# A change to a kernel

A Trainium2 kernel in Tile for eight cores. Each change is traced through the code before it is run; then its result is given, and at the end why.

## The inputs

From the reference program:

~~~python
D_MODEL = 2048
BATCH = 1
SEQ = 256
DEPTH = 1
D_MIX = D_MODEL
RET_HEADS = 4
RET_DK = 256
RET_DV = 256
RET_CHUNK = 128
ROPE_BASE = 10000.0
NSA_HEADS = 8
NSA_KV_GROUPS = 2
NSA_HPG = NSA_HEADS // NSA_KV_GROUPS
NSA_DH = 128
CMP_LEN = 32
CMP_STRIDE = 16
SEL_LEN = 64
SEL_TOPK = 16
SEL_Q_BLOCK = 64
WIN = 512
WIN_Q_BLOCK = 128
N_BRANCH = 3
REL_BUCKETS = 32
REL_MAX_DIST = 128
D_FF = 5632
EPS = 1e-6
NEG = -1e30
FORCE = 1e4
RET_W = RET_HEADS * RET_DV
NSA_W = NSA_HEADS * NSA_DH
KV_W = NSA_KV_GROUPS * NSA_DH
IN_SPLITS = [RET_HEADS * RET_DK, RET_HEADS * RET_DK, RET_W, RET_W, NSA_W,
             KV_W, KV_W, KV_W, KV_W, KV_W, KV_W, NSA_HEADS * N_BRANCH]
D_IN = sum(IN_SPLITS)
kernel_name = "hymba_retnet_nsa_macaron_block"
_drawn_inputs = setup_float32
def setup_float32(seed: int = 0) -> dict:
    key = jax.random.key(0)
    ks = jax.random.split(key, 24)
    f32 = jnp.float32
    def nrm(k, shape, scale):
        return jax.random.normal(k, shape, f32) * scale
    def gain(k, shape):
        return 1.0 + 0.05 * jax.random.normal(k, shape, f32)
    L, dh = CMP_LEN, NSA_DH
    return {
        "x": nrm(ks[0], (BATCH, SEQ, D_MODEL), 1.0),
        "ffn1_norm": gain(ks[1], (DEPTH, D_MODEL)),
        "ffn1_w1": nrm(ks[2], (DEPTH, D_MODEL, D_FF), D_MODEL ** -0.5),
        "ffn1_w3": nrm(ks[3], (DEPTH, D_MODEL, D_FF), D_MODEL ** -0.5),
        "ffn1_w2": nrm(ks[4], (DEPTH, D_FF, D_MODEL), D_FF ** -0.5),
        "mix_norm": gain(ks[5], (DEPTH, D_MODEL)),
        "w_in": nrm(ks[6], (DEPTH, D_MODEL, D_IN), D_MODEL ** -0.5),
        "ret_gn_gain": gain(ks[7], (DEPTH, RET_W)),
        "cmp_pe_k": nrm(ks[8], (DEPTH, L, dh), 0.1),
        "cmp_w1_k": nrm(ks[9], (DEPTH, L, dh, dh), (L * dh) ** -0.5),
        "cmp_w2_k": nrm(ks[10], (DEPTH, dh, dh), dh ** -0.5),
        "cmp_pe_v": nrm(ks[11], (DEPTH, L, dh), 0.1),
        "cmp_w1_v": nrm(ks[12], (DEPTH, L, dh, dh), (L * dh) ** -0.5),
        "cmp_w2_v": nrm(ks[13], (DEPTH, dh, dh), dh ** -0.5),
        "w_out": nrm(ks[14], (DEPTH, D_MIX, D_MODEL), D_MIX ** -0.5),
        "ffn2_norm": gain(ks[15], (DEPTH, D_MODEL)),
        "ffn2_w1": nrm(ks[16], (DEPTH, D_MODEL, D_FF), D_MODEL ** -0.5),
        "ffn2_w3": nrm(ks[17], (DEPTH, D_MODEL, D_FF), D_MODEL ** -0.5),
        "ffn2_w2": nrm(ks[18], (DEPTH, D_FF, D_MODEL), D_FF ** -0.5),
        "rel_bias": nrm(ks[19], (NSA_HEADS, REL_BUCKETS), 0.5),
        "final_norm": gain(ks[20], (D_MODEL,)),
    }
def setup_float32(seed=0):
    import zlib
    import numpy as np
    out = dict(_drawn_inputs(seed))
    spreads = {}
    factors = {'ret_gn_gain': 3.027, 'cmp_pe_k': 31.297, 'cmp_pe_v': 3.189, 'ffn2_norm': 3.023}
    for name, (base, spread) in spreads.items():
        noise = np.random.default_rng([zlib.crc32(name.encode()), seed]).standard_normal(out[name].shape)
        drawn = base * np.exp(spread * noise) if base else spread * noise
        out[name] = __import__('jax').numpy.asarray(drawn.astype(out[name].dtype))
    for name, factor in factors.items():
        out[name] = (out[name] * factor).astype(out[name].dtype)
    return out
def setup_inputs():
    return {k: jnp.asarray(v).astype(jnp.bfloat16) for k, v in setup_float32(0).items()}
~~~

## The kernel

This version passes the check below. Parts that the changes do not touch are left out, as marked.

~~~python
import numpy as np
import concourse.bass as bass
from concourse import mybir
BF = mybir.dt.bfloat16
F32 = mybir.dt.float32
I32 = mybir.dt.int32
ACT = mybir.ActivationFunctionType
OP = mybir.AluOpType
AX = mybir.AxisListType
AXES = ("core_a", "core_b", "hbm")
ALL = [list(range(8))]
EPS = 1e-6
NEG = -1e30
def input_shard_spec():
    col = (None, None, AXES)
    row = (None, AXES, None)
    return {
        "ffn1_w1": col, "ffn1_w3": col, "ffn1_w2": row,
        "ffn2_w1": col, "ffn2_w3": col, "ffn2_w2": row,
    }
def _bf16(a):
    import ml_dtypes
    return np.asarray(a, dtype=np.float32).astype(ml_dtypes.bfloat16)
def _bucket(n):
    n = np.maximum(n, 0)
    nf = np.maximum(n, 1).astype(np.float32)
    large = 16 + (np.log(nf / np.float32(16)) / np.float32(np.log(8.0)) * np.float32(16)).astype(np.int32)
    return np.where(n < 16, n, np.minimum(large, 31))
def _constants():
# ... lines 30 to 44 left out
    for j in range(384):
# ... lines 46 to 48 left out
        if rel >= 0:
            oh[int(_bucket(np.array(rel))), j] = 1
        else:
            oh[32, j] = 1
    c["oh"] = _bf16(oh)
    c["fold"] = (np.arange(128)[:, None] % 16 == np.arange(128)[None, :] // 8).astype(np.float32)
    c["rowv"] = (np.arange(128) >= 31).astype(np.float32)[:, None]
    return c
FB = [(0, 128), (128, 128), (256, 128), (384, 64), (448, 128), (576, 128)]
W1O = [0, 128, 256, 384, 1152, 1280]
W3O = [768, 896, 1024, 448, 512, 640]
def kernel(tc, ins, outs):
    nc = tc.nc
    E = mybir.EngineType
    with tc.manual_schedule():
        _kernel(tc, ins, outs)
def _kernel(tc, ins, outs):
    nc = tc.nc
    V, S, G, T, Y = nc.vector, nc.scalar, nc.gpsimd, nc.tensor, nc.sync
    dr = {n: nc.inline_tensor(a, name="k_" + n) for n, a in _constants().items()}
    pid = nc.partition_id()
    why = "partition_id is in range(8)"
    h4 = nc.s_assert_within(pid >> 1, 0, 3, skip_runtime_bounds_check_because=why)
    g2 = nc.s_assert_within(pid >> 2, 0, 1, skip_runtime_bounds_check_because=why)
# ... lines 73 to 76 left out
    def load(out, in_, depth=None):
        depth = depth0[0] if depth is None else depth
        i = Y.dma_start(out=out, in_=in_)
        if depth and len(bulk) >= depth:
            tc.add_manual_dep(i.ins, bulk[-depth].ins.name, sync_dep, reason="bulk depth")
        bulk.append(i)
    with tc.sbuf_pool(name="wt", bufs=1) as wp, tc.sbuf_pool(name="sb", bufs=1) as sb, \
            tc.sbuf_pool(name="tmp", bufs=3) as tp, tc.psum_pool(name="ps", bufs=1) as pp, \
            tc.tile_pool(name="dr", bufs=1, space=bass.MemoryType.DRAM) as dp:
        def ps_up(shape, dt=F32, name="up"):
            return pp.tile(shape, dt, tag="up", bufs=4, name=name)
        def ps_pq(shape, name="pq"):
            return pp.tile(shape, F32, tag="pq", bufs=1, name=name)
        def ps_ms(shape, dt=F32, name="ms"):
            return pp.tile(shape, dt, tag="ms", bufs=3, name=name)
        def t1k(shape, dt, name):
            return tp.tile(shape, dt, tag="t1k", bufs=6, name=name)
        def t2k(shape, dt, name):
            return tp.tile(shape, dt, tag="t2k", bufs=2, name=name)
        def sends():
            return [sb.tile([128, 8, 16, 16], BF, tag=f"snd{t}", name=f"snd{t}") for t in range(2)]
        ident = sb.tile([128, 128], BF, name="ident")
        S.dma_start(out=ident[:], in_=dr["ident"][:, :])
        gains = sb.tile([64, 128], BF, name="gains")
        S.dma_start(out=gains[0:16, :], in_=ins["ffn1_norm"][0].rearrange("(k p) -> k p", p=128))
        S.preload_act_table(ACT.Silu)
        xn = [sb.tile([128, 2048], BF, tag=f"xn{t}", name=f"xn{t}") for t in range(2)]
        xg = sb.tile([128, 16, 256], BF, tag="xg", name="xg")
        def load_x(c):
            for t in range(2):
                load(xn[t][:, 1024 * c:1024 * c + 1024], ins["x"][0, 128 * t:128 * t + 128, 1024 * c:1024 * c + 1024])
        load_x(0)
        onesm = sb.tile([128, 128], BF, name="onesm")
# ... lines 110 to 112 left out
        epsc = sb.tile([128, 1], F32, name="epsc")
        V.memset(epsc[:], EPS)
        rbT = sb.tile([33, 2], BF, name="rbT")
        V.memset(rbT[:], NEG)
        G.dma_start(out=rbT[0:32, :], in_=ins["rel_bias"][bass.ds(h4 * 2, 2), :].rearrange("h b -> b h"))
        oh = t1k([33, 384], BF, "oh")
        G.dma_start(out=oh[:], in_=dr["oh"][:, :])
        xrow = wp.tile([16, 2, 2048], BF, tag="wkv", name="xrow")
        w13 = {}
        w2 = {}
        def load_up(f, part, hook={}):
            if part == 0:
                w13[f] = wp.tile([128, 16, 1408], BF, tag="w13", name="w13")
# ... lines 126 to 138 left out
        def load_dn(f):
            w = wp.tile([128, 6, 2048], BF, tag="w2", name="w2")
            w2[f] = w
            for c in range(0, 2048, 1024):
                for j, (o, n) in enumerate(FB):
                    load(w[0:n, j, c:c + 1024], ins[f"{f}_w2"][0, o:o + n, c:c + 1024])
        load_up("ffn1", 0, {4: lambda: load_x(1)})
        load(xrow[:], ins["x"][0].rearrange("(t p) d -> p t d", t=2)[bass.ds(pid * 16, 16), :, :])
        load_up("ffn1", 1)
        load_dn("ffn1")
        G.memset(w2["ffn1"][64:128, 3, :], 0.0)
        cs = sb.tile([128, 3, 256], F32, name="cs")
        dec = sb.tile([128, 2, 128], F32, name="dec")
        rgain = sb.tile([128, 256], BF, name="rgain")
        rowv = sb.tile([128, 1], F32, name="rowv")
        def recv(tag, name, n=256):
            return [sb.tile([128, 8, n], BF, tag=f"{tag}{t}", name=f"{name}{t}") for t in range(2)]
        ra1, ga1, kvr = recv("ra", "ra1"), recv("ga", "ga1"), recv("kvr", "kvr", 192)
        ccs = []
        def send(dst, src, a2a):
            cc, i = ccs[-1]
            sem = cc.sems[i]
            ccs[-1][1] += 1
            if a2a:
                inc = cc.remote_dma_broadcast_einops(dst, src, remote_sem=sem, rearrange="R p S f -> S p R f")
            else:
                inc = cc.remote_dma_broadcast_einops(dst, src, remote_sem=sem, repeat="R p f -> S p R f")
            return lambda: cc.wait_inc(sem, inc, acquire=[dst])
        def rsq(y, x, t):
            yi = y.bitcast(I32)
            V.tensor_scalar(out=yi, in0=x.bitcast(I32), scalar1=1, scalar2=None, op0=OP.logical_shift_right)
            V.tensor_scalar(out=yi, in0=yi, scalar1=-1, scalar2=0x5F3759DF, op0=OP.mult, op1=OP.add)
            for _ in range(3):
                V.tensor_tensor(out=t, in0=y, in1=y, op=OP.mult)
                V.scalar_tensor_tensor(out=t, in0=t, scalar=-0.5, in1=x, op0=OP.mult, op1=OP.mult)
                V.scalar_tensor_tensor(out=y, in0=t, scalar=1.5, in1=y, op0=OP.add, op1=OP.mult)
        def kv3(ap):
            return ap.rearrange("p (k n) -> p k n", k=16)
        def partial(j0s, lhs, rhs, snd):
            nj = len(j0s)
            banks = [ps_up([128, 4, 128], name=f"pd{q}") for q in range(4)]
            def mm(q, js):
                for b in range(4):
                    for j in js:
                        T.matmul(banks[q][:, b, :], lhs(j, 4 * q + b), rhs(j), start=(b == 0 and j == j0s[0]),
                                 stop=(j == j0s[-1]), skip_group_check=True)
            def ev(q):
                o = snd[:, :, 4 * q:4 * q + 4, :].rearrange("p r k n -> p k r n")
                i = banks[q][:].rearrange("p k (r n) -> p k r n", r=8)
                if q % 2 == 0:
                    V.tensor_copy(o, i)
                else:
                    S.activation(o, i, ACT.Copy)
            return mm, ev
        last, fold = [None], [None]
        def reduce_norm(t, rcv, res, half, g0, snd, transpose, newton):
            ps = ps_ms([128, 256])
            for s in range(8):
                last[0] = T.matmul(ps[:], ident[:], rcv[:, s, :], start=(s == 0), stop=(s == 7))
            V.scalar_tensor_tensor(out=res, in0=ps[:], scalar=half, in1=res, op0=OP.mult, op1=OP.add)
            sq = tp.tile([128, 16, 16], BF, tag="sq2", name="sq2", bufs=2)
            S.activation(sq[:], kv3(res), ACT.Square)
            gb_ = gcol[:, g0:g0 + 16].unsqueeze(2).to_broadcast([128, 16, 16])
            if transpose:
                y = tp.tile([128, 2, 16, 8], BF, tag="zf", name="zf", bufs=2)
                V.tensor_tensor(out=y[:].rearrange("p j n c -> p c j n"), in0=kv3(res).rearrange("p (c j) n -> p c j n", j=2),
                                in1=gb_.rearrange("p (c j) n -> p c j n", j=2), op=OP.mult)
            else:
                y = t1k([128, 16, 16], F32, "xgn")
                V.tensor_tensor(out=y[:], in0=kv3(res), in1=gb_, op=OP.mult)
            yield
            N = 1 if transpose else 16
            pst = ps_ms([128, N])
            if transpose:
                for k in range(0, 16, 8):
                    T.matmul(pst[:], sq[:, k:k + 8, :].rearrange("p k n -> p (k n)"), onesm[:, 0:1], start=(k == 0), stop=(k == 8))
                pcol = tp.tile([128, 1], F32, tag="pcol", name="pcol", bufs=2)
                V.tensor_copy(pcol[:], pst[:])
                pt = ps_ms([128, 2, 128], BF)
                for j in range(2):
                    T.transpose(pt[:, j, :], y[:, j].rearrange("p n c -> p (n c)"), ident[:])
                pst = ps_ms([128, 1])
                T.matmul(pst[:], fold[0][:], pcol[:], start=True, stop=True)
            else:
                for k in range(16):
                    T.matmul(pst[:], onesm[:], sq[:, k, :], start=(k == 0), stop=(k == 15))
            ms = tp.tile([128, 3, 16], F32, tag="msv", name="msv", bufs=2)
            if newton:
                V.tensor_scalar(out=ms[:, 0, 0:N], in0=pst[:], scalar1=EPS, scalar2=None, op0=OP.add)
                rsq(ms[:, 1, 0:N], ms[:, 0, 0:N], ms[:, 2, 0:N])
            else:
                S.activation(ms[:, 0, 0:N], pst[:], ACT.Ln, bias=epsc[:, 0:1])
                S.activation(ms[:, 1, 0:N], ms[:, 0, 0:N], ACT.Exp, scale=-0.5)
            if transpose:
                V.tensor_scalar(out=snd, in0=pt[:].rearrange("p j d -> p (j d)"), scalar1=ms[:, 1, 0:1], scalar2=None, op0=OP.mult)
            else:
                V.tensor_tensor(out=kv3(snd), in0=y[:], in1=ms[:, 1, :].unsqueeze(1).to_broadcast([128, 16, 16]), op=OP.mult)
            yield
        with tc.collective(replica_groups=ALL, shared_outs=[a[:] for a in ra1 + ga1 + kvr], sems=15) as cc:
            ccs.append([cc, 0])
            gcol = sb.tile([128, 64], F32, name="gcol")
            def gain_cols(r0, r1):
                psg = ps_ms([128, 64], BF)
                T.transpose(psg[:, 0:r1 - r0], gains[r0:r1, :], ident[r0:r1, r0:r1])
                V.tensor_copy(gcol[:, r0:r1], psg[:, 0:r1 - r0])
            identf = sb.tile([128, 128], F32, name="identf")
            V.tensor_copy(identf[:], ident[:])
            onesf = sb.tile([128, 128], F32, tag="onesf", name="onesf")
            G.memset(onesf[:], 1.0)
            sq = [sb.tile([128, 16, 128], BF, tag="snd1" if t else "snd0", name=f"sq{t}") for t in range(2)]
            def xpose(k0):
                for t in range(2):
                    tok = slice(128 * t, 128 * t + 128)
                    pt = ps_ms([128, 4, 128], BF)
                    for k in range(4):
                        T.transpose(pt[:, k, :], xn[t][:, 128 * (k0 + k):128 * (k0 + k) + 128], ident[:])
                    if t == 0 and k0 == 0:
                        gain_cols(0, 16)
                    if k0 == 4 and t == 1:
                        for k in range(4):
                            S.activation(xg[:, k0 + k, tok], pt[:, k, :], ACT.Copy, scale=gcol[:, k0 + k:k0 + k + 1])
                    else:
                        V.tensor_tensor(out=xg[:, k0:k0 + 4, tok], in0=pt[:],
                                        in1=gcol[:, k0:k0 + 4].unsqueeze(2).to_broadcast([128, 4, 128]), op=OP.mult)
            xpose(0)
            xpose(4)
            ssq = sb.tile([128, 2], F32, name="ssq")
            for t in range(2):
                S.activation(sq[t][:].rearrange("p k n -> p (k n)"), xn[t][:], ACT.Square, accum_out=ssq[:, t:t + 1])
            w = w13["ffn1"]
            h1 = sb.tile([128, 6, 256], BF, tag="h", name="h1")
            R0 = sb.tile([128, 256], F32, name="R0")
            G.memset(h1[64:128, 3, :], 0.0)
            def glu_r(p1, p3, o3, out, np_, tok):
                n = tok.stop - tok.start
                a = t1k([128, n], F32, "glu_a")
                b = t1k([128, n], F32, "glu_b")
                s = t1k([128, n], F32, "glu_s")
                V.tensor_tensor(out=a[0:np_, :], in0=p1, in1=R0[0:np_, tok], op=OP.mult)
                S.activation(s[0:np_, :], a[0:np_, :], ACT.Silu)
                V.tensor_tensor(out=b[0:np_, :], in0=p3, in1=R0[o3:o3 + np_, tok], op=OP.mult)
                V.tensor_tensor(out=out, in0=s[0:np_, :], in1=b[0:np_, :], op=OP.mult)
            def up1a(hook):
                banks = [ps_up([128, 2, 256], name=f"up{j}") for j in range(3)]
                for k in range(16):
                    if k in hook:
                        hook[k]()
                    for j in range(3):
                        for s, o in enumerate((W1O[j], W3O[j])):
                            T.matmul(banks[j][:, s, :], w[:, k, o:o + 128], xg[:, k, :],
                                     start=(k == 0 and s == 0), stop=(k == 15), skip_group_check=True)
                for j in range(3):
                    glu_r(banks[j][:, 0, :], banks[j][:, 1, :], 0, h1[:, j, :], 128, slice(0, 256))
            def up1b(t, cut):
                tok = slice(128 * t, 128 * t + 128)
                b0 = ps_ms([128, 3, 128], name="upb0") if t else ps_up([128, 3, 128], name="upb0")
                b1 = ps_ms([128, 2, 128], name="upb1") if t else ps_pq([128, 2, 128], name="upb1")
                acc = [(b0[:, 0, :], 384), (b0[:, 1, :], W1O[4]), (b0[:, 2, :], W3O[4]),
                       (b1[:, 0, :], W1O[5]), (b1[:, 1, :], W3O[5])]
                for k in range(16):
                    if k == cut:
                        yield
                    for i, (p, o) in enumerate(acc):
                        T.matmul(p, w[:, k, o:o + 128], xg[:, k, tok], start=(k == 0 and i in (0, 3)), stop=(k == 15),
                                 skip_group_check=True)
                glu_r(b0[0:64, 0, :], b0[64:128, 0, :], 64, h1[0:64, 3, tok], 64, tok)
                glu_r(b0[:, 1, :], b0[:, 2, :], 0, h1[:, 4, tok], 128, tok)
                glu_r(b1[:, 0, :], b1[:, 1, :], 0, h1[:, 5, tok], 128, tok)
                yield
            dgs = []
            udr = dp.tile([2, 128, 384], BF, name="udr")
            tb = sb.tile([128, 2, 256], BF, name="tb")
            usb = sb.tile([2, 384], BF, name="usb")
            def stats():
                ms0 = tp.tile([128, 3, 2], F32, tag="ms0", name="ms0", bufs=1)
                V.tensor_scalar(out=ms0[:, 0, :], in0=ssq[:], scalar1=1.0 / 2048, scalar2=EPS, op0=OP.mult, op1=OP.add)
                rsq(ms0[:, 1, :], ms0[:, 0, :], ms0[:, 2, :])
                for t in range(2):
                    dg = t1k([128, 128], F32, "dg")
                    V.tensor_scalar(out=dg[:], in0=identf[:], scalar1=ms0[:, 1, t:t + 1], scalar2=None, op0=OP.mult)
                    dgs.append(dg)
                gain_cols(0, 64)
                psu = ps_ms([2, 384])
                T.matmul(psu[:], rbT[:], oh[:], start=True, stop=True)
                V.tensor_copy(usb[:], psu[:])
            def rows():
                pr = ps_ms([128, 2, 128])
                for t in range(2):
                    T.matmul(pr[:, t, :], onesf[:], dgs[t][:], start=True, stop=True)
                V.tensor_copy(R0[:], pr[:].rearrange("p a b -> p (a b)"))
            up1a({2: lambda: xpose(8), 4: lambda: xpose(12), 6: stats, 11: rows})
            xres = sb.tile([128, 2, 256], F32, name="xres")
            pxs = ps_ms([128, 2, 16, 16], BF)
# ... lines 332 to 338 left out
            wi = wp.tile([128, 16384], BF, name="wi")
            wqr = wi[:].rearrange("p (b k f) -> p b k f", b=4, k=16)
            wqn = wi[:, 0:4096].rearrange("p (k f) -> p k f", k=16)
            wgt6 = wp.tile([128, 16, 6], BF, name="wgt6")[:]
            cw = wi[:, 8192:16384].rearrange("p (i c j f) -> p i c j f", i=2, c=16, j=2)
            wkv = wp.tile([128, 16, 256], BF, tag="wkv", name="wkv")
            wiv = ins["w_in"][0].rearrange("(k p) f -> p k f", p=128)
            cw2 = wp.tile([128, 2, 128], BF, name="cw2")
            pe = wp.tile([32, 2, 128], BF, name="pe")
# ... lines 348 to 375 left out
            wo = sb.tile([128, 2, 2048], BF, tag="xg", name="wo")
# ... lines 377 to 383 left out
            fold[0] = sb.tile([128, 128], F32, tag="onesf", name="fold")
            load(fold[0][:], dr["fold"][:, :])
            def down(f, t, h, snd, between={}, firsts=3):
                mm, ev = partial(list(range(6)), lambda j, b: w2[f][:, j, 128 * b:128 * b + 128], h, snd)
                a, b = [0, 1, 2], [3, 4, 5]
# ... lines 389 to 398 left out
            def flat(s):
                return s[:].rearrange("p r k n -> p r (k n)")
            snd = sends()
            x1s = [sb.tile([128, 256], BF, tag=f"xs{t}", name=f"x1s{t}") for t in range(2)]
            waits = [None] * 4
            down("ffn1", 0, lambda j: h1[:, j, 0:128], snd[0], firsts=2)
            waits[0] = send(ra1[0][:], flat(snd[0]), True)
            waits[0]()
            def rn1(t):
                return reduce_norm(t, ra1[t], xres[:, t, :], 0.5, 16, x1s[t][:], False, False)
# ... lines 409 to 411 left out
            down("ffn1", 1, lambda j: h1[:, j, 128:256], snd[1], {1: [rn], 2: [rn]})
            waits[2] = send(ga1[0][:], x1s[0][:], False)
            waits[2]()
            waits[1] = send(ra1[1][:], flat(snd[1]), True)
            kvs = [sb.tile([128, 192], BF, name=f"kvs{t}") for t in range(2)]
            xot = [sb.tile([128, 16, 8, 16], BF, tag=f"xn{t}", name=f"xo{t}") for t in range(2)]
            xos = [xo[:].rearrange("p k r n -> p k (r n)") for xo in xot]
            def natural(t):
                xo = xot[t]
                v = ga1[t][:].rearrange("p r (k n) -> p k r n", k=16)
                V.tensor_copy(xo[:, 0:8], v[:, 0:8])
                V.tensor_copy(xo[:, 8:16], v[:, 8:16])
            def kv_proj(t, nat=True):
                if nat:
                    natural(t)
                pk = ps_ms([128, 192])
                for k in range(16):
                    T.matmul(pk[:], xos[t][:, k, :], wkv[:, k, 64:256], start=(k == 0), stop=(k == 15))
                S.activation(kvs[t][:], pk[:], ACT.Copy)
# ... lines 431 to 436 left out
            def gk(g, k):
                return g[:].rearrange("p r (k n) -> p r k n", k=16)[:, :, k, :]
            qkT = [sb.tile([128, 4, 128], BF, name=f"qkT{t}") for t in range(2)]
            vN = [sb.tile([128, 256], BF, name=f"vN{t}") for t in range(2)]
            gN = [sb.tile([128, 256], BF, name=f"gN{t}") for t in range(2)]
            yT = [sb.tile([128, 2, 128], BF, name=f"yT{t}") for t in range(2)]
            kvT = sb.tile([128, 2, 256], BF, name="kvT")
            kcT = sb.tile([128, 2, 2, 256], BF, name="kcT")
            kvn = [sb.tile([128, 4, 128], BF, name=f"kvn{t}") for t in range(2)]
            kcd = sb.tile([128, 2, 2, 2, 64], BF, name="kcd")
            ped = sb.tile([32, 2, 2, 2, 64], BF, name="ped")
            gat = [sb.tile([128, 6], F32, name=f"gat{t}") for t in range(2)]
            hdn = sb.tile([128, 2, 16], BF, name="hdn")
            cpe = sb.tile([128, 2], F32, name="cpe")
            kcm = sb.tile([128, 16], BF, name="kcm")
            vcm = sb.tile([16, 128], BF, name="vcm")
            mixt = [sb.tile([128, 512], F32, name=f"mixt{t}") for t in range(2)]
            sTs = [sb.tile([128, 2, 128], BF, name=f"sT{t}") for t in range(2)]
            ybs = [sb.tile([128, 256], BF, name=f"yb{t}") for t in range(2)]
            smx = [sb.tile([128, 2, 2, 3], F32, name=f"smx{t}") for t in range(2)]
            pTs = [sb.tile([128, 2, 4, 128], BF, name=f"pTs{t}") for t in range(2)]
            cae = [[sb.tile([128, 2, 8], F32, name=f"c{i}{t}") for i in "ae"] for t in range(2)]
            wgts = [sb.tile([128, 2, 3], F32, name=f"wgt{t}") for t in range(2)]
            pcms = [sb.tile([128, 2, 16], BF, name=f"pcm{t}") for t in range(2)]
            def qk_ret(t, pT, bs):
                for b in bs:
                    for k in range(16):
                        T.matmul(pT[:, b, :], wqr[:, b // 2, k, 128 * (b % 2):128 * (b % 2) + 128], gk(ga1[t], k),
                                 start=(k == 0), stop=(k == 15))
            def rotary(t, pT):
                tok = slice(128 * t, 128 * t + 128)
                m1 = t2k([128, 4, 128], F32, "m1")
                m2 = t2k([128, 2, 2, 128], F32, "m2")
                pT4 = pT[:].rearrange("p (a b) n -> p a b n", a=2)
                V.tensor_tensor(out=m1[:], in0=pT[:], in1=cs[:, 0:1, tok].to_broadcast([128, 4, 128]), op=OP.mult)
                V.tensor_tensor(out=m2[:, :, 0, :], in0=pT4[:, :, 1, :], in1=cs[:, 2:3, tok].to_broadcast([128, 2, 128]), op=OP.mult)
                V.tensor_tensor(out=m2[:, :, 1, :], in0=pT4[:, :, 0, :], in1=cs[:, 1:2, tok].to_broadcast([128, 2, 128]), op=OP.mult)
                V.tensor_tensor(out=qkT[t][:], in0=m1[:], in1=m2[:].rearrange("p a b n -> p (a b) n"), op=OP.add)
            def v_ret(t):
                pN = ps_up([128, 256])
                for k in range(16):
                    T.matmul(pN[:], xos[t][:, k, :], wqr[:, 2, k, :], start=(k == 0), stop=(k == 15))
                S.activation(vN[t][:], pN[:], ACT.Copy)
            def g_ret(t):
                pN = ps_up([128, 256])
                for k in range(16):
                    T.matmul(pN[:], xos[t][:, k, :], wqr[:, 3, k, :], start=(k == 0), stop=(k == 15))
                e = mixt[t][:, 0:256]
                a = mixt[t][:, 256:512]
                S.activation(e, pN[:], ACT.Exp, scale=-1.0)
                V.tensor_tensor(out=a, in0=pN[:], in1=rgain[:], op=OP.mult)
                return e, a
            def gate_ret(t, e, a):
                S.activation(e, e, ACT.Ln, bias=1.0)
                S.activation(e, e, ACT.Exp, scale=-1.0)
                V.tensor_tensor(out=gN[t][:], in0=a, in1=e, op=OP.mult)
            def scores_ret(t):
                nb = t + 1
                sT = sTs[t]
                pS = ps_ms([128, 2, 128])
                for i in range(nb):
                    for c in range(2):
                        T.matmul(pS[:, i, :], qkT[t - i][:, 2 + c, :], qkT[t][:, c, :], start=(c == 0), stop=(c == 1))
                V.tensor_tensor(out=sT[:, 0:nb, :], in0=pS[:, 0:nb, :], in1=dec[:, 0:nb, :], op=OP.mult)
            def apply_ret(t):
                nb = t + 1
                sT = sTs[t]
                pY = ps_up([128, 256])
                for i in range(nb):
                    T.matmul(pY[:], sT[:, i, :], vN[t - i][:], start=(i == 0), stop=(i == nb - 1))
                return pY
            def norm_a(t, pY):
                st = tp.tile([128, 6], F32, tag="st", name="st", bufs=2)
                mv = tp.tile([128, 2], F32, tag="mv", name="mv", bufs=2)
                V.bn_stats(out=st[:], in_=pY[:])
                V.bn_aggr(out=mv[:], in_=st[:])
                rs = tp.tile([128, 2], F32, tag="rs", name="rs", bufs=2)
                S.activation(rs[:, 1:2], mv[:, 1:2], ACT.Ln, bias=epsc[:, 0:1])
                S.activation(rs[:, 0:1], rs[:, 1:2], ACT.Exp, scale=-0.5)
                yn = t1k([128, 256], F32, "yn")
                V.tensor_scalar(out=yn[:], in0=pY[:], scalar1=mv[:, 0:1], scalar2=rs[:, 0:1], op0=OP.subtract, op1=OP.mult)
                return yn
            def norm_b(t, yn):
                yb = ybs[t]
                V.tensor_tensor(out=yb[:], in0=yn[:], in1=gN[t][:], op=OP.mult)
                return yb
            def out_ret(t, yb):
                pt = ps_ms([128, 2, 128], BF)
                for m in range(2):
                    T.transpose(pt[:, m, :], yb[:, 128 * m:128 * m + 128], ident[:])
                V.tensor_copy(yT[t][:], pt[:])
            def q_nsa(t, pT, bs=(0, 1)):
                for b in bs:
                    for k in range(16):
                        T.matmul(pT[:, b, :], wqn[:, k, 128 * b:128 * b + 128], gk(ga1[t], k), start=(k == 0), stop=(k == 15))
                if 1 in bs:
                    S.activation(qkT[t][:, 0:2, :], pT[:, 0:2, :], ACT.Copy, scale=128 ** -0.5)
            def gates_nsa(t):
                pG = ps_ms([128, 6])
                for k in range(16):
                    T.matmul(pG[:], xos[t][:, k, :], wgt6[:, k, :], start=(k == 0), stop=(k == 15))
                S.activation(gat[t][:], pG[:], ACT.Exp, scale=-1.0)
            def doubled(out, in_):
                n = out.shape[0]
                V.tensor_copy(out, in_.rearrange("p (d j) -> p j d", j=2).unsqueeze(2).to_broadcast([n, 2, 2, 64]))
            def kc_store(pt, c0, n):
                V.tensor_copy(kcT[0:64, :, :, c0:c0 + n], pt[0:64].rearrange("p (i j) n -> p i j n", i=2))
                o = 1 if c0 == 0 else 0
                S.activation(kcT[64:128, :, :, c0 + o - 1:c0 + n - 1],
                             pt[64:128, :, o:n].rearrange("p (i j) n -> p i j n", i=2), ACT.Copy)
            def kv_prep(t):
                v = kvr[t][:].rearrange("p r f -> p (r f)").rearrange("p (s f) -> p s f", s=6)[:, :, bass.ds(g2 * 128, 128)]
                V.tensor_copy(kvn[t][:], v[:, 2:6])
                for i in range(2):
                    doubled(kcd[:, i], v[:, i])
                pt = ps_ms([128, 2, 128], BF)
                for i in range(2):
                    T.transpose(pt[:, i, :], kvn[t][:, 2 * i, :], ident[:])
                V.tensor_copy(kvT[:, :, 128 * t:128 * t + 128], pt[:])
                pt = ps_ms([128, 4, 128], BF)
                for i in range(2):
                    for j in range(2):
                        T.transpose(pt[:, 2 * i + j, :], kcd[:, i, j].rearrange("p l d -> p (l d)"), ident[:])
                kc_store(pt[:], 128 * t, 128)
            def warm(n):
                wm = ps_ms([128, 512], name="wm")
                for _ in range(n):
                    T.matmul(wm[:], ident[:], wkv[:, 0:2, :].rearrange("p k f -> p (k f)"), start=True, stop=True)
            def cmp_pe():
                for i in range(2):
                    doubled(ped[:, i], pe[:, i, :])
                pp_ = ps_ms([128, 4, 32], BF)
                for i in range(2):
                    for j in range(2):
                        T.transpose(pp_[:, 2 * i + j, :], ped[:, i, j].rearrange("p l d -> p (l d)"), ident[0:32, 0:32])
                kc_store(pp_[:], 128, 32)
            def compress_mm(t):
                n0, n = (0, 7) if t == 0 else (7, 8)
                a, e = cae[t]
                m = 9 if t == 0 else 8
                pc = ps_ms([128, 2, 9])
                for i in range(2):
                    for l in range(32):
                        st = 16 * n0 + l - l % 2
                        T.matmul(pc[:, i, 0:m], cw[:, i, l // 2, l % 2, :], kcT[:, i, l % 2, st:st + 16 * (m - 1) + 1:16],
                                 start=(l == 0), stop=(l == 31))
                if t == 0:
                    V.tensor_copy(cpe[:], pc[:, :, 8])
                V.tensor_tensor(out=a[:, :, 0:n], in0=pc[:, :, 0:n], in1=cpe[:].unsqueeze(2).to_broadcast([128, 2, n]), op=OP.add)
                S.activation(e[:, :, 0:n], a[:, :, 0:n], ACT.Exp, scale=-1.0)
            def compress_h(t):
                n0, n = (0, 7) if t == 0 else (7, 8)
                a, e = cae[t]
                V.tensor_scalar(out=e[:, :, 0:n], in0=e[:, :, 0:n], scalar1=1.0, scalar2=None, op0=OP.add)
                V.reciprocal(e[:, :, 0:n], e[:, :, 0:n])
                V.tensor_tensor(out=hdn[:, :, n0:n0 + n], in0=e[:, :, 0:n], in1=a[:, :, 0:n], op=OP.mult)
            def compress_out(t):
                N = 7 if t == 0 else 15
                pk = ps_ms([128, 16])
                T.matmul(pk[:, 0:N], cw2[:, 0, :], hdn[:, 0, 0:N], start=True, stop=True)
                V.tensor_copy(kcm[:, 0:N], pk[:, 0:N])
                pv = ps_ms([16, 128])
                T.matmul(pv[0:N, :], hdn[:, 1, 0:N], cw2[:, 1, :], start=True, stop=True)
                S.activation(vcm[0:N, :], pv[0:N, :], ACT.Copy)
            class Soft:
                def __init__(self, t):
                    self.t, self.K = t, 128 * (t + 1)
                    self.N = 7 if t == 0 else 15
                    self.T0 = 128 if t == 0 else 0
                    self.mx, self.sm = smx[t][:, 0], smx[t][:, 1]
                    self.pr = mixt[t][:].bitcast(BF).rearrange("p (h b n) -> p h b n", h=2, b=2)
                    self.pcm = pcms[t]
                def logits(self):
                    t, K = self.t, self.K
                    self.pS = []
                    for h in range(2):
                        pS = ps_up([128, 2, 256])
                        for b in range(2):
                            T.matmul(pS[:, b, 0:K], ident[:], tb[:, h, self.T0:256], start=True, stop=False,
                                     skip_group_check=True)
                            for kb in range(t + 1):
                                ks = slice(128 * kb, 128 * kb + 128)
                                T.matmul(pS[:, b, ks], qkT[t][:, h, :], kvT[:, b, ks], start=False, stop=(kb == t),
                                         skip_group_check=True)
                        self.pS.append(pS)
                def exps(self, h):
                    K = self.K
                    V.tensor_reduce(out=self.mx[:, h, 1:3], in_=self.pS[h][:, :, 0:K], op=OP.max, axis=AX.X, negate=True)
                    for b in range(2):
                        S.activation(self.pr[:, h, b, 0:K], self.pS[h][:, b, 0:K], ACT.Exp, bias=self.mx[:, h, 1 + b:2 + b],
                                     accum_out=self.sm[:, h, 1 + b:2 + b])
                def cmp_branch(self):
                    t, N = self.t, self.N
                    off = self.T0 + 31
                    pC = ps_ms([128, 2, 16])
                    for h in range(2):
                        T.matmul(pC[:, h, 0:N], ident[:], tb[:, h, off:off + 16 * (N - 1) + 1:16], start=True, stop=False)
                        T.matmul(pC[:, h, 0:N], qkT[t][:, h, :], kcm[:, 0:N], start=False, stop=True)
                    V.tensor_reduce(out=self.mx[:, :, 0], in_=pC[:, :, 0:N], op=OP.max, axis=AX.X, negate=True)
                    for h in range(2):
                        S.activation(self.pcm[:, h, 0:N], pC[:, h, 0:N], ACT.Exp, bias=self.mx[:, h, 0:1],
                                     accum_out=self.sm[:, h, 0:1])
                def wgt(self, b0, b1):
                    t = self.t
                    w = wgts[t][:, :, b0:b1]
                    V.scalar_tensor_tensor(out=w, in0=gat[t][:].rearrange("p (h b) -> p h b", h=2)[:, :, b0:b1], scalar=1.0,
                                           in1=self.sm[:, :, b0:b1], op0=OP.add, op1=OP.mult)
                    V.reciprocal(w, w)
                    if b0 == 0 and t == 0:
                        V.tensor_scalar(out=w, in0=w, scalar1=rowv[:, 0:1], scalar2=None, op0=OP.mult)
                def scale(self, b0, b1):
                    t, N, K = self.t, self.N, self.K
                    for h in range(2):
                        for b in range(b0, b1):
                            x = self.pr[:, h, b - 1, 0:K] if b else self.pcm[:, h, 0:N]
                            V.tensor_scalar(out=x, in0=x, scalar1=wgts[t][:, h, b:b + 1], scalar2=None, op0=OP.mult)
                def turn(self):
                    nb = self.t + 1
                    for h in range(2):
                        pt = ps_ms([128, 4, 128], BF)
                        for b in range(2):
                            for kb in range(nb):
                                T.transpose(pt[:, nb * b + kb, :], self.pr[:, h, b, 128 * kb:128 * kb + 128], ident[:])
                        pT = pTs[self.t][:, h]
                        if h:
                            S.activation(pT[:, 0:2 * nb, :], pt[:, 0:2 * nb, :], ACT.Copy)
                        else:
                            V.tensor_copy(pT[:, 0:2 * nb, :], pt[:, 0:2 * nb, :])
                def out(self):
                    t, nb, N = self.t, self.t + 1, self.N
                    pt = ps_ms([128, 2, 128], BF)
                    for h in range(2):
                        T.transpose(pt[0:N, h, :], self.pcm[:, h, 0:N], ident[:])
                    pTc = tp.tile([16, 2, 128], BF, tag="pTc", name="pTc", bufs=1)
                    V.tensor_copy(pTc[0:N], pt[0:N])
                    for h in range(2):
                        po = ps_ms([128, 128])
                        for b in range(2):
                            for kb in range(nb):
                                T.matmul(po[:], kvn[kb][:, 1 + 2 * b, :], pTs[t][:, h, nb * b + kb, :],
                                         start=(b == 0 and kb == 0), stop=False)
                        T.matmul(po[:], vcm[0:N, :], pTc[0:N, h, :], start=False, stop=True)
                        if h:
                            V.tensor_copy(yT[t][:, h, :], po[:])
                        else:
                            S.activation(yT[t][:, h, :], po[:], ACT.Copy)
            def outproj(t, snd):
                mm, ev = partial([0, 1], lambda j, b: wo[:, j, 128 * b:128 * b + 128], lambda j: yT[t][:, j, :], snd)
                for q in range(4):
                    mm(q, [0, 1])
                    ev(q)
            snd = sends()
            pq = [ps_pq([128, 4, 128], name="pq0"), None]
            with tc.If((pid & 1) == 0) as br:
                qk_ret(0, pq[0], (0, 1))
                rn = rn1(1)
                next(rn)
                qk_ret(0, pq[0], (2,))
                next(rn)
                qk_ret(0, pq[0], (3,))
            with br.Else():
                q_nsa(0, pq[0])
                rn = rn1(1)
                next(rn)
                gates_nsa(0)
                cmp_pe()
                next(rn)
                warm(4)
            waits[3] = send(ga1[1][:], x1s[1][:], False)
            wkv0()
            waits[3]()
            with tc.If((pid & 1) == 0) as br:
                rotary(0, pq[0])
                v_ret(0)
                scores_ret(0)
                kv_proj(1)
            with br.Else():
                kv_prep(0)
                warm(1)
                sf0 = Soft(0)
                sf0.logits()
                sf0.exps(0)
                sf0.exps(1)
                natural(1)
                compress_mm(0)
                sf0.wgt(1, 3)
                compress_h(0)
                kv_proj(1, False)
                sf0.scale(1, 3)
            wkv1 = send(kvr[1][:], kvs[1][:], False)
            wkv1()
            pq[1] = ps_pq([128, 4, 128], name="pq1")
            with tc.If((pid & 1) == 0) as br:
                pY = apply_ret(0)
                yn = norm_a(0, pY)
                ea0 = g_ret(0)
                gate_ret(0, *ea0)
                yb = norm_b(0, yn)
                qk_ret(1, pq[1], (0, 1))
                out_ret(0, yb)
                qk_ret(1, pq[1], (2,))
                outproj(0, snd[0])
                qk_ret(1, pq[1], (3,))
            with br.Else():
                compress_out(0)
                q_nsa(1, pq[1], (0,))
                sf0.cmp_branch()
                sf0.turn()
                q_nsa(1, pq[1], (1,))
                gates_nsa(1)
                sf0.wgt(0, 1)
                sf0.scale(0, 1)
                sf0.out()
                kv_prep(1)
                outproj(0, snd[0])
            wx = [None] * 8
            wx[0] = send(rb[0][:], flat(snd[0]), True)
            wx[0]()
            x2s = [sb.tile([128, 256], BF, tag=f"xs{t}", name=f"x2s{t}") for t in range(2)]
            def rn2(t, newton):
                return reduce_norm(t, rb[t], xres[:, t, :], 1.0, 32, x2s[t][:], False, newton)
            with tc.If((pid & 1) == 0) as br:
                rotary(1, pq[1])
                v_ret(1)
                scores_ret(1)
                ea1 = g_ret(1)
                gate_ret(1, *ea1)
                rn = rn2(0, False)
                next(rn)
                next(rn)
            with br.Else():
                sf1 = Soft(1)
                sf1.logits()
                sf1.exps(0)
                sf1.exps(1)
                compress_mm(1)
                sf1.wgt(1, 3)
                compress_h(1)
                sf1.scale(1, 3)
                rn = rn2(0, False)
                next(rn)
                compress_out(1)
                sf1.cmp_branch()
                sf1.turn()
                sf1.wgt(0, 1)
                sf1.scale(0, 1)
                next(rn)
            wx[2] = send(gb[0][:], x2s[0][:], False)
            with tc.If((pid & 1) == 0) as br:
                pY = apply_ret(1)
                yn = norm_a(1, pY)
                yb = norm_b(1, yn)
                out_ret(1, yb)
                outproj(1, snd[1])
            with br.Else():
                sf1.out()
                outproj(1, snd[1])
            rn = [None, rn2(1, True)]
            wx[1] = send(rb[1][:], flat(snd[1]), True)
            wx[2]()
            wx[1]()
            w = w13["ffn2"]
            h2a = sb.tile([128, 2, 6, 128], BF, tag="h", name="h2")
            h2 = [h2a[:, t] for t in range(2)]
            V.memset(h2a[64:128, :, 3, :], 0.0)
            snd = sends()
            def up2(t, steps):
                for i in range(3):
                    bank = ps_up([128, 4, 128], name=f"u{i}")
                    js = (2 * i, 2 * i + 1)
                    n = 0
                    for b, j in enumerate(js):
                        offs = (384,) if j == 3 else (W1O[j], W3O[j])
                        for s, o in enumerate(offs):
                            for f in steps.get((i, n), ()):
# ... lines 812 to 815 left out
                    for b, j in enumerate(js):
                        s = t1k([128, 128], F32, "glu_s")
                        if j == 3:
                            S.activation(s[0:64, :], bank[0:64, b, :], ACT.Silu)
                            V.tensor_tensor(out=h2[t][0:64, j, :], in0=s[0:64, :], in1=bank[64:128, b, :], op=OP.mult)
                        else:
                            S.activation(s[:], bank[:, b, :], ACT.Silu)
                            V.tensor_tensor(out=h2[t][:, j, :], in0=s[:], in1=bank[:, 2 + b, :], op=OP.mult)
            S.preload_act_table(ACT.Silu)
            step = lambda g: [lambda: next(g)]
            up2(0, {(1, 2): step(rn[1]), (2, 1): step(rn[1])})
            wx[3] = send(gb[1][:], x2s[1][:], False)
            down("ffn2", 0, lambda j: h2[0][:, j, :], snd[0])
            wx[4] = send(ra3[0][:], flat(snd[0]), True)
            wx[3]()
            wx[4]()
            ox = [sb.tile([128, 256], BF, tag=f"xs{t}", name=f"ox{t}") for t in range(2)]
# ... lines 833 to 845 left out
            tc.add_manual_dep(Y.dma_start(out=ov[0], in_=ga3[0][:]).ins, last[0].ins.name, sync_dep, reason="after the exchange")
# ... lines 847 to 852 left out
~~~

## The check

Each version is built for the chip and then run in the instruction-level simulator with its race detector on. The run must end, and the outputs must be finite and agree with the reference within bounds. A version can fail by a data race, a semaphore race, a deadlock, NaN or inf, wrong values, a read of memory that it has not written, or a refusal by the build. The simulator fills memory that was never written with NaN and refuses most reads of bytes that still belong to an earlier tile. Tile gives a tile its slot at its first write; tiles of one tag take their slots in the order in which the code first writes them, while other ready work may be reordered; a deadlock over slots is found when the kernel is built.

## Change 1, to the kernel above

~~~diff
--- before.py
+++ after.py
@@ -477,16 +477,17 @@
                 for k in range(16):
                     T.matmul(pN[:], xos[t][:, k, :], wqr[:, 2, k, :], start=(k == 0), stop=(k == 15))
                 S.activation(vN[t][:], pN[:], ACT.Copy)
-            def g_ret(t):
-                pN = ps_up([128, 256])
+            def g_ret(t, pN, cut):
                 for k in range(16):
+                    if k == cut:
+                        yield
                     T.matmul(pN[:], xos[t][:, k, :], wqr[:, 3, k, :], start=(k == 0), stop=(k == 15))
+                yield
+            def gate_ret(t, pN):
                 e = mixt[t][:, 0:256]
                 a = mixt[t][:, 256:512]
                 S.activation(e, pN[:], ACT.Exp, scale=-1.0)
                 V.tensor_tensor(out=a, in0=pN[:], in1=rgain[:], op=OP.mult)
-                return e, a
-            def gate_ret(t, e, a):
                 S.activation(e, e, ACT.Ln, bias=1.0)
                 S.activation(e, e, ACT.Exp, scale=-1.0)
                 V.tensor_tensor(out=gN[t][:], in0=a, in1=e, op=OP.mult)
@@ -505,7 +506,7 @@
                 for i in range(nb):
                     T.matmul(pY[:], sT[:, i, :], vN[t - i][:], start=(i == 0), stop=(i == nb - 1))
                 return pY
-            def norm_a(t, pY):
+            def norm_a(t, pY, yn=None):
                 st = tp.tile([128, 6], F32, tag="st", name="st", bufs=2)
                 mv = tp.tile([128, 2], F32, tag="mv", name="mv", bufs=2)
                 V.bn_stats(out=st[:], in_=pY[:])
@@ -513,7 +514,7 @@
                 rs = tp.tile([128, 2], F32, tag="rs", name="rs", bufs=2)
                 S.activation(rs[:, 1:2], mv[:, 1:2], ACT.Ln, bias=epsc[:, 0:1])
                 S.activation(rs[:, 0:1], rs[:, 1:2], ACT.Exp, scale=-0.5)
-                yn = t1k([128, 256], F32, "yn")
+                yn = t1k([128, 256], F32, "yn") if yn is None else yn
                 V.tensor_scalar(out=yn[:], in0=pY[:], scalar1=mv[:, 0:1], scalar2=rs[:, 0:1], op0=OP.subtract, op1=OP.mult)
                 return yn
             def norm_b(t, yn):
@@ -705,14 +706,16 @@
             waits[3] = send(ga1[1][:], x1s[1][:], False)
             wkv0()
             waits[3]()
+            pg = [ps_up([128, 256], name="pg0"), None]
             with tc.If((pid & 1) == 0) as br:
                 rotary(0, pq[0])
                 v_ret(0)
+                gr = g_ret(0, pg[0], 9)
+                next(gr)
                 scores_ret(0)
                 kv_proj(1)
             with br.Else():
                 kv_prep(0)
-                warm(1)
                 sf0 = Soft(0)
                 sf0.logits()
                 sf0.exps(0)
@@ -729,8 +732,8 @@
             with tc.If((pid & 1) == 0) as br:
                 pY = apply_ret(0)
                 yn = norm_a(0, pY)
-                ea0 = g_ret(0)
-                gate_ret(0, *ea0)
+                next(gr)
+                gate_ret(0, pg[0])
                 yb = norm_b(0, yn)
                 qk_ret(1, pq[1], (0, 1))
                 out_ret(0, yb)
@@ -739,13 +742,13 @@
                 qk_ret(1, pq[1], (3,))
             with br.Else():
                 compress_out(0)
+                sf0.turn()
+                sf0.cmp_branch()
                 q_nsa(1, pq[1], (0,))
-                sf0.cmp_branch()
-                sf0.turn()
+                sf0.wgt(0, 1)
+                sf0.scale(0, 1)
                 q_nsa(1, pq[1], (1,))
                 gates_nsa(1)
-                sf0.wgt(0, 1)
-                sf0.scale(0, 1)
                 sf0.out()
                 kv_prep(1)
                 outproj(0, snd[0])
@@ -755,15 +758,20 @@
             x2s = [sb.tile([128, 256], BF, tag=f"xs{t}", name=f"x2s{t}") for t in range(2)]
             def rn2(t, newton):
                 return reduce_norm(t, rb[t], xres[:, t, :], 1.0, 32, x2s[t][:], False, newton)
+            pg[1] = ps_up([128, 256], name="pg1")
+            yns = sb.tile([128, 256], F32, name="yns")
             with tc.If((pid & 1) == 0) as br:
                 rotary(1, pq[1])
                 v_ret(1)
                 scores_ret(1)
-                ea1 = g_ret(1)
-                gate_ret(1, *ea1)
                 rn = rn2(0, False)
                 next(rn)
+                pY = apply_ret(1)
+                norm_a(1, pY, yns)
+                gr = g_ret(1, pg[1], 9)
+                next(gr)
                 next(rn)
+                next(gr)
             with br.Else():
                 sf1 = Soft(1)
                 sf1.logits()
@@ -772,23 +780,22 @@
                 compress_mm(1)
                 sf1.wgt(1, 3)
                 compress_h(1)
+                compress_out(1)
                 sf1.scale(1, 3)
                 rn = rn2(0, False)
                 next(rn)
-                compress_out(1)
                 sf1.cmp_branch()
-                sf1.turn()
-                sf1.wgt(0, 1)
-                sf1.scale(0, 1)
                 next(rn)
             wx[2] = send(gb[0][:], x2s[0][:], False)
             with tc.If((pid & 1) == 0) as br:
-                pY = apply_ret(1)
-                yn = norm_a(1, pY)
-                yb = norm_b(1, yn)
+                gate_ret(1, pg[1])
+                yb = norm_b(1, yns)
                 out_ret(1, yb)
                 outproj(1, snd[1])
             with br.Else():
+                sf1.wgt(0, 1)
+                sf1.scale(0, 1)
+                sf1.turn()
                 sf1.out()
                 outproj(1, snd[1])
             rn = [None, rn2(1, True)]
~~~

### Trace

1. The diff, in order.
   - `g_ret` becomes a generator that fills a caller's `pN` and pauses at `cut`. The Exp and the `rgain` product move to `gate_ret`.
   - `norm_a` gains an optional `yn`.
   - `pg[0]` (tag `up`, one bank) is made before the third If. Nine of its matmuls move into that If's even branch. `warm(1)` (tag `ms`) goes from the odd branch.
   - The fourth If finishes and gates `pg[0]`. Its odd branch runs `turn` and `cmp_branch` earlier, and `wgt(0,1)` and `scale(0,1)` before the second `q_nsa`.
   - `pg[1]` (`up`) and `yns` ([128,256] F32, a new `sb` tag) are added.
   - The fifth If's even branch takes in `apply_ret(1)`, `norm_a` and all of `g_ret(1)`, and loses the gating. Its odd branch moves `compress_out(1)` up and loses `turn`, `wgt(0,1)` and `scale(0,1)`.
   - The sixth If receives the gating on even cores and those three calls on odd cores.

2. Generator trips. `g_ret(0, pg[0], 9)`: the first `next` issues k=0..8, with start at k=0, and yields at k=9. The second `next` issues k=9..15, with stop at k=15, and stops at the last `yield`. That makes sixteen products, none twice. For t=1 the two calls sit either side of the second `next(rn)`, with the same 9+7 split. `gate_ret` follows the second `next` in both cases, so no partial sum is read.

3. Does anything clear the accumulation bits while the group is open? The PSUM page of the Trainium skill says that a `first_mm` clears the whole 2 KiB bank on the quadrants it writes. `pg` is 256 fp32 columns, 1 KiB, padded to its own bank. Between the halves for t=0, PE runs `scores_ret` and `kv_proj` (tag `ms`) and `apply_ret` (another `up` slot). For t=1 it runs rn's `pst` matmuls (`ms`). No `start=True` lands in the open bank as long as its slot is held, which the next step checks.

4. Slots of `up` (four) around `pg[0]`. The third If first-writes `v_ret` pN, `pg0`, then in the odd branch pS0 and pS1: four tiles, four slots. In the fourth If `apply_ret`'s pY can take pN's old slot, pN having been read by the Copy into `vN`. `outproj(0, snd[0])` then first-writes four `pd` banks, one after another. On even cores `gate_ret(0, pg[0])` reads `pg0` before it in code, and `norm_a` has read pY. The readers of `pg0` need PE results issued earlier and nothing from `pd`, so `pd` waits on work that is able to finish. On odd cores nothing touches `pg0`, and its last accessor in the code precedes the Else. Could a tile living from one branch to a later If be trouble? `pq[0]` already does so: written in the second If and read by `rotary` in the third. No cycle.

5. Slots around `pg[1]`. The fifth If first-writes pN, pY, `pg1`, pS0, pS1, five tiles; pN is read within `v_ret`, so its slot can come free. In the sixth If `gate_ret(1, pg[1])` precedes `outproj(1, snd[1])`, so four banks come free. `rn2` uses only `ms`. Up2's `up` tiles come later. This closes.

6. Slots of `ms` (three). Even, fifth If: `scores_ret` pS, then rn's `ps`, read by the `scalar_tensor_tensor` before the yield, then `pst`. `apply_ret` and `g_ret` hold none. Odd, fifth If: `compress_mm` pc, `compress_out` pk and pv, rn `ps`, `cmp_branch` pC, rn `pst`. Each is consumed inside its own call. The removed `warm(1)` wrote a bank that nobody reads.

7. Moved reads on odd cores. `sf0.turn` reads `self.pr`, scaled by `sf0.scale(1, 3)` in the third If. `sf0.cmp_branch` reads `kcm`, written by `compress_out(0)` just above, and `qkT[0]`. `wgt(0, 1)` reads `sm[:, :, 0]` from `cmp_branch` and `gat[0]` from the second If, while `gates_nsa(1)` writes `gat[1]`. `out` still follows `scale(0,1)` and `turn`. For t=1, `compress_out(1)` needs `hdn` 0..14: columns 0..6 come from t=0 and 7..14 from `compress_h(1)`, which stays above it. Its overwrite of `kcm` and `vcm` follows `sf0.out` in the previous If. `pr` is scaled by (1,3) in the fifth If and turned in the sixth, so the values agree.

8. Moved reads on even cores. `apply_ret(1)` reads `sTs[1]`, `vN[0]` and `vN[1]`, written by `scores_ret(1)`, `v_ret(0)` and `v_ret(1)` earlier. `g_ret(0)` in the third If reads `xos[0]` and `wqr[:, 3]`; `v_ret(0)` reads the same `xos[0]` just before. The load of the `wqr` quarter is in left-out lines, but its write to `wi` is a tracked tile write. `mixt[1]` now goes unused until the sixth If, where e and a are both written in `gate_ret` before Ln reads e. `yns` is written whole by `norm_a(1, pY, yns)` and read by `norm_b(1, yns)`; both index it as `yn[:]`.

9. Legality. `gate_ret` reads PSUM `pN` on ScalarE, and on VectorE with `rgain` in SBUF, one PSUM input only. ScalarE and VectorE both read one bank: the PSUM page calls two engines on one bank a collision, but Tile serializes any same-bank pair of engines within a tensor, and the old `g_ret` had the same pair. `norm_a` writes fp32 to SBUF.

10. SBUF growth: `yns` adds 1024 B per partition. Printed `wp` tags: 8192+45056+24576+32768+192+512+512 = 111808. Printed `tp`: 6144+4096+1024+1024 plus about 1000 of small tiles, near 13272. Printed `sb` tags come to roughly 86972. The sum is near 212052, against the Trainium skill's roughly 208 KiB usable (212992). With `yns` that is about 213076, so is it refused? The tags of `rb`, `gb`, `ra3` and `ga3` are in left-out lines. If `rb` and `gb` had tags of their own, the passing version would already stand 16 KiB higher, above that figure, so the builder's actual limit is not fixed by what is printed. The total cannot be formed. This remains an open risk, not a finding.

11. Exchanges. `send(gb[0][:], x2s[0][:], False)` still follows the second `next(rn)` in both branches. `rb[1]` is sent after both `outproj(1)`. The number and order of sends are the same on every core, so semaphore indices do not move.

12. Weighing. No access is found unordered, unwritten or doubled. The riskiest new access is the `pg[0]` group left open across two Ifs. It closes on `gate_ret(0, pg[0])` standing before `outproj(0, snd[0])`, with its own padded bank. The remaining doubt is space for `yns`, which would be a build refusal. The forecast is a pass.

Verdict before the run: it passes the check (chance of passing: 70 in 100).

### Result

The version was refused by the build.

~~~text
ValueError: Not enough space for pool "tmp" with 13.15625 kb per partition, max_allocated=0 in MemoryType.SB. There was 12.53125 kb per partition left
Pool allocated at kernel.py:102
~~~

## Trying a fix

Step 10 left this as an open risk. Pool `tmp` asks for 13.15625 KiB per partition and finds 12.53125 KiB left, so it is 0.625 KiB (640 B) short. The new line `yns = sb.tile([128, 256], F32, name="yns")` takes 256 x 4 = 1024 B in pool `sb`. Without it 13.53125 KiB would be left, 384 B more than `tmp` needs. A repair has to keep the normalised values from the fifth If to `norm_b(1, yns)` in the sixth without new bytes. `mixt[1]` cannot serve, since `gate_ret(1, pg[1])` overwrites both its halves first. `mixt[0]` can: its last printed uses are `gate_ret(0, pg[0])` on even cores and `sf0.turn()` on odd cores, both in the fourth If. No other printed line of the change adds SBUF.

~~~diff
--- before.py
+++ after.py
@@ -760,5 +760,5 @@
                 return reduce_norm(t, rb[t], xres[:, t, :], 1.0, 32, x2s[t][:], False, newton)
             pg[1] = ps_up([128, 256], name="pg1")
-            yns = sb.tile([128, 256], F32, name="yns")
+            yns = mixt[0][:, 0:256]
             with tc.If((pid & 1) == 0) as br:
                 rotary(1, pq[1])
~~~

The 1024 B go back, so `tmp` fits with 384 B to spare. The slice has the same shape and dtype, and `yn[:]` of a slice is again that slice. Its write follows every printed use of `mixt[0]`, through tracked accesses. What remains is what the refusal hid: `pg[0]` and `pg[1]` are written in even arms only and held across joins, which could disturb the slots of `up`. The printed order closes, so a pass is likely. Chance of passing: 84 in 100.

The patched version was refused by the build.

~~~text
bass_rust.AddressConflictError: PSUM address conflict at byte 12288: <flattened_from_branch:tile_context_88_test_kernel:2:12288:14336> (collapsed span of a nested block) overlaps tile pg0_1283 [12288:14336); writes=['I-1319', 'I-1320', 'I-1321', 'I-1322', 'I-1323', 'I-1324', 'I-1325', 'I-1326', 'I-1327', 'I-1504', 'I-1505', 'I-1506', 'I-1507', 'I-1508', 'I-1509', 'I-1510'], release=['I-3088'], and both can be live at once: neither is done with these bytes (a tile released, other memory past its last access) before every write of the other, as ordered by dependencies, and they are not in branches that exclude each other (incomparable start values — items at one key must form a chain (totally ordered starts)). Other memory read before any write counts as live from the program start. To fix, place one of them at other bytes, or, unless one is memory allocated before this TileContext began, make the later one's writes wait until the earlier one is done.
~~~

### A second try, on top of the first

The space fault is gone; the run shows a second one that it hid. `pg0`, PSUM bytes 12288 to 14336, overlaps the collapsed span of a nested block. Its nine writes I-1319 to I-1327 and seven writes I-1504 to I-1510 are the two parts of `g_ret(0, pg[0], 9)`, in even arms of the third and fourth Ifs. Nothing in the odd arms writes it, yet tag `up` there serves `sf0.logits()` and `outproj`; one of these likely got its slot. `pq0` crosses joins in a tag with one slot and no competitor. `pg1` makes the same slip, filled in the fifth If and read in the sixth. This repair keeps each such bank inside one arm. Evacuating into `mixt` there does so, keeping both early starts and the later gating.

~~~diff
--- before.py
+++ after.py
@@ -478,15 +478,18 @@
                     T.matmul(pN[:], xos[t][:, k, :], wqr[:, 2, k, :], start=(k == 0), stop=(k == 15))
                 S.activation(vN[t][:], pN[:], ACT.Copy)
-            def g_ret(t, pN, cut):
+            def g_ret(t, cut):
+                pN = ps_up([128, 256])
                 for k in range(16):
                     if k == cut:
                         yield
                     T.matmul(pN[:], xos[t][:, k, :], wqr[:, 3, k, :], start=(k == 0), stop=(k == 15))
-                yield
-            def gate_ret(t, pN):
                 e = mixt[t][:, 0:256]
                 a = mixt[t][:, 256:512]
                 S.activation(e, pN[:], ACT.Exp, scale=-1.0)
                 V.tensor_tensor(out=a, in0=pN[:], in1=rgain[:], op=OP.mult)
+                yield
+            def gate_ret(t):
+                e = mixt[t][:, 0:256]
+                a = mixt[t][:, 256:512]
                 S.activation(e, e, ACT.Ln, bias=1.0)
                 S.activation(e, e, ACT.Exp, scale=-1.0)
@@ -707,12 +710,12 @@
             wkv0()
             waits[3]()
-            pg = [ps_up([128, 256], name="pg0"), None]
             with tc.If((pid & 1) == 0) as br:
                 rotary(0, pq[0])
                 v_ret(0)
-                gr = g_ret(0, pg[0], 9)
+                gr = g_ret(0, 9)
                 next(gr)
                 scores_ret(0)
                 kv_proj(1)
+                next(gr)
             with br.Else():
                 kv_prep(0)
@@ -733,6 +736,5 @@
                 pY = apply_ret(0)
                 yn = norm_a(0, pY)
-                next(gr)
-                gate_ret(0, pg[0])
+                gate_ret(0)
                 yb = norm_b(0, yn)
                 qk_ret(1, pq[1], (0, 1))
@@ -759,5 +761,4 @@
             def rn2(t, newton):
                 return reduce_norm(t, rb[t], xres[:, t, :], 1.0, 32, x2s[t][:], False, newton)
-            pg[1] = ps_up([128, 256], name="pg1")
             yns = mixt[0][:, 0:256]
             with tc.If((pid & 1) == 0) as br:
@@ -769,5 +770,5 @@
                 pY = apply_ret(1)
                 norm_a(1, pY, yns)
-                gr = g_ret(1, pg[1], 9)
+                gr = g_ret(1, 9)
                 next(gr)
                 next(rn)
@@ -789,5 +790,5 @@
             wx[2] = send(gb[0][:], x2s[0][:], False)
             with tc.If((pid & 1) == 0) as br:
-                gate_ret(1, pg[1])
+                gate_ret(1)
                 yb = norm_b(1, yns)
                 out_ret(1, yb)
~~~

Each gate bank is now allocated, filled and read within one arm, as the passing `g_ret` did, so no `up` tile of the change crosses a join. Only SBUF data crosses: `mixt[0]` and `mixt[1]` for the gates, and `yns` in `mixt[0]` after `gate_ret(0)` has read it. The fifth If holds at most pN, pY and the gate bank beside each other, within four slots. The remaining risk is a further fault that the build has hidden, for instance in the reordered odd arms. Chance of passing: 88 in 100.

The patched version passed the check.

The run confirms that both refusals are gone; it was not run on a chip. The patch cures both faults for the check. It gives up the split of `g_ret(0)` over two Ifs: its last seven products now run in the third, and both gate banks are evacuated before the joins. Only `pg0` was named by the build, so the slip in `pg1` is not proven, nor was its hunk tested alone.

## Why change 1 failed

The rule that decides the first refusal is capacity per partition. The message gives the two figures, and the SBUF page of the Trainium skill gives roughly 208 KiB usable. Before the change no `yns` existed, and the kernel fitted with 384 B to spare. `tmp` did not grow: its printed tiles, with small ones rounded up to 32 B, come to exactly 13472 B.

The second refusal follows the rule that its message states. Two tiles may share bytes only if one is done with them before every write of the other, as ordered by dependencies, or if they lie in branches that exclude each other. A tile written in an arm of one If and used again in a later one meets neither condition against a tile of the other arm that takes its slot. The message names only `pg0` and the collapsed span of a nested block, so it is inferred that the span belongs to an odd arm and which tile it holds. Before the change `g_ret` made, filled and read its bank inside one arm, so no `up` tile of the gates stayed live across a join.

On a chip. The build refuses this version, so no program exists and nothing reaches a chip.

The trace in hindsight. Step 10 reached the first fault and then set it aside. It computed "about 213076, so is it refused?" against 212992, then argued that `rb` and `gb` with tags of their own would put the passing version far above the limit, so "the builder's actual limit is not fixed". The inference runs the other way: since the earlier version builds, those receive buffers likely share slots already counted, and the printed sum stands as a lower bound.

Its numbers were also loose. With 32 B rounding, `tmp` is 13472 B, not near 13272 (its own terms give 13288). The printed `sb` tags come to 87168 B, not 86972. With `wt` at 111808 B, that is 212448 B, leaving 544 B below 208 KiB. Adding 1024 B overshoots by 480 B. The message says 640 B, so 160 B are not explained by printed lines.

Step 4 asked the right question about the second fault, whether a tile may live from one branch to a later If, and answered it with `pq[0]`. That tile is written in both arms, in a tag with one slot. `pg[0]` is written in even arms only, in a tag with four slots that the odd arms also use. The step looked for a cycle and not for an overlap of bytes. Step 12 then counted on `pg[0]` having "its own padded bank", which the message contradicts, and forecast a pass.

To carry over. When a change adds an SBUF tile with its own tag to a kernel near the roughly 208 KiB limit, sum the pools in bytes with small tiles rounded up. Use the fact that the earlier version builds to bound the unprinted tags, not to set the sum aside. When a PSUM or SBUF tile is first written in one arm and used again after the join, check which tiles of its tag the other arm writes meanwhile.
